# A change to a kernel

A Trainium2 kernel in raw Bass. Each change is traced through the code before it is run; then its result is given, and at the end why.

## The inputs

From the reference program:

~~~python
D_MODEL = 2048
BATCH = 1
SEQ = 256
DEPTH = 2
MIX_WIDTH = D_MODEL
A_HEAD_DIM = 64
A_WIDTH = 3 * D_MODEL // 8
A_Q_HEADS = A_WIDTH // A_HEAD_DIM
A_KV_HEADS = A_Q_HEADS // 3
A_GROUP = A_Q_HEADS // A_KV_HEADS
A_KV_WIDTH = A_KV_HEADS * A_HEAD_DIM
WINDOW = 128
ATTN_BLOCK = 128
ROPE_THETA = 500000.0
ROT_DIM = A_HEAD_DIM // 4
B_WIDTH = D_MODEL // 4
B_CONV_WIDTH = 31
C_HEAD_DIM = 128
C_HEADS = (MIX_WIDTH - A_WIDTH - B_WIDTH) // C_HEAD_DIM
C_WIDTH = C_HEADS * C_HEAD_DIM
C_CONV_WIDTH = 4
CHUNK = 64
EPS = 1e-6
MAX_POS_OFFSET = 4096
COL_SPLITS = (A_WIDTH, A_KV_WIDTH, A_KV_WIDTH, A_WIDTH,
              2 * B_WIDTH, B_WIDTH,
              3 * C_WIDTH, C_HEADS, C_HEADS, C_WIDTH)
IN_COLS = sum(COL_SPLITS)
HEAD_V = 128
N_HEADS_TOTAL = D_MODEL // HEAD_V
DIFF_HEADS = N_HEADS_TOTAL // 2
GLA_HEADS = N_HEADS_TOTAL // 4
RET_HEADS = N_HEADS_TOTAL - DIFF_HEADS - GLA_HEADS
DIFF_QK = HEAD_V // 2
GLA_DK = HEAD_V // 2
GLA_DV = HEAD_V
GLA_TAU = 16.0
def setup_inputs(seed=0):
    out = dict(first_inputs(seed))
    for name, value in second_inputs(seed + 1).items():
        if name != "x":
            out[name + "_2"] = value
    return out
def setup_inputs(seed=0):
    import zlib
    import numpy as np
    out = dict(_drawn_inputs(seed))
    spreads = {}
    factors = {'q_norm_w': 8.0,
     'k_norm_w': 8.0,
     'sinks': 18.779,
     'b_conv_b': 3.23,
     'b_ln_w': 6.011,
     'b_ln_b': 6.714,
     'b_pw_b': 3.665,
     'c_onorm_w': 3.172,
     'gla_gate_b_2': 4.125,
     'head_gain_2': 3.266,
     'ln2_g_2': 3.252,
     'conv_b_2': 3.287,
     'final_g_2': 8.457}
    for name, (base, spread) in spreads.items():
        noise = np.random.default_rng([zlib.crc32(name.encode()), seed]).standard_normal(out[name].shape)
        drawn = base * np.exp(spread * noise) if base else spread * noise
        out[name] = __import__('jax').numpy.asarray(drawn.astype(out[name].dtype))
    for name, factor in factors.items():
        out[name] = (out[name] * factor).astype(out[name].dtype)
    return out
~~~

## The kernel

This version passes the check below. Parts that the changes do not touch are left out, as marked.

~~~python
from contextlib import ExitStack
import math
import numpy as np
import concourse.bass as bass
from concourse import mybir
F32 = mybir.dt.float32
F32R = mybir.dt.float32r
I32 = mybir.dt.int32
ACT = mybir.ActivationFunctionType
ALU = mybir.AluOpType
AX = mybir.AxisListType
MUL, ADD, SUB, MAX, MIN, GE = ALU.mult, ALU.add, ALU.subtract, ALU.max, ALU.min, ALU.is_ge
D, T, IN1, IN2, DFF = 2048, 256, 6668, 6176, 5632
# ... lines 14 to 54 left out
class Steps:
    def __init__(self, sem, names):
        self.sem, self.names = sem, names
# ... lines 58 to 60 left out
    def __call__(self, name):
        assert self.names[self.count] == name, (name, self.names[self.count])
        self.count += 1
        return self.sem, 1
    def at(self, name):
        return self.sem, self.place[name]
class Count:
    def __init__(self, sem):
        self.sem = sem
    def __call__(self):
        return self.sem, 1
    def at(self, n):
        return self.sem, n + 1
# ... lines 74 to 89 left out
def walk(e, chunks):
# ... lines 91 to 127 left out
    for l in range(2):
# ... lines 129 to 131 left out
        for name, _ in C1CH:
# ... lines 133 to 139 left out
    for l in range(2):
# ... lines 141 to 143 left out
        for name, _ in C2CH:
# ... lines 145 to 173 left out
C1CH = [("uba", [(2048, 512)]), ("ubg", [(2560, 512)]), ("ba", [(5888, 12)]), ("qkv0", [(3584, 512)]), ("qkv1", [(4096, 512)]),
        ("qkv2", [(4608, 512)]), ("qa0", [(0, 512)]), ("qa1", [(512, 512)]), ("qkv3", [(5120, 512)]),
        ("qkv4", [(5632, 256), (5900, 256)]), ("zc", [(6156, 512)]), ("va", [(1024, 256), (1792, 256)]),
# ... lines 177 to 183 left out
MERGED = {"1o": [k for _, t in MERGE1 for k in t], "2o": [k for _, t in MERGE2 for k in t]}
# ... lines 185 to 226 left out
def program(nc, a, out):
    with ExitStack() as ctx:
        def sb(name, shape, dt=F32):
            return ctx.enter_context(nc.sbuf_tensor(name, shape, dt))
        def sem(name):
            return ctx.enter_context(nc.semaphore(name))
        def steps(name, names):
            return Steps(sem(name), names)
        def count(name):
            return Count(sem(name))
        T, A, V, G, Y = nc.tensor, nc.scalar, nc.vector, nc.gpsimd, nc.sync
# ... lines 238 to 244 left out
        AR = sb("AR", [128, 16896])
        SM = sb("SM", [128, 768])
        with nc.sbuf_tensor("Zh", [128, 8, 256], F32R) as Zh, nc.sbuf_tensor("Zl", [128, 8, 256], F32R) as Zl:
            pass
        ZA = sb("ZA", [128, 4096])
        ONES = sb("ONES", [128, 128])
        C1 = sb("C1", [128, 1544])
# ... lines 252 to 257 stand in the diff
        ident = C1[:, 0:128]
        UINC = C1[:, 128:256]
        MINC = C1[:, 256:384]
        MS = [C1[:, 384 + 128 * n:512 + 128 * n] for n in range(7)]
        MATT = C1[:, 1280:1536]
        MCAU = C1[:, 1408:1536]
        INVF = C1[:, 1536:1544]
        EPS = SM[:, 766:767]
        def ar(o, *shape, of=AR):
# ... lines 267 to 281 left out
        def bank(b, n=512):
            return PS[:, b, 0:n]
# ... lines 284 to 292 left out
        raw_in = [sem(f"raw_in{i}") for i in range(NRAW)]
        narrow_in = sem("narrow_in")
        raw_at, landed = {}, [0] * NRAW
        for j, (mat, segs, width, row, kp) in enumerate(plan):
# ... lines 297 to 300 left out
                raw_at[j] = narrow_in, 16 * (1 + sum(1 for i in range(j) if plan[i][4] != KP))
        w_hi, w_lo, w_used = count("w_hi"), count("w_lo"), count("w_used")
        x_added = count("x_added")
        p_sq, p_sum, p_rs = count("p_squares"), count("p_sum"), count("p_rstd")
        p_tr, p_gt, p_hi, p_lo = count("p_turned"), count("p_gained"), count("p_hi"), count("p_lo")
# ... lines 306 to 322 stand in the diff
        ea, ep, ed = [], [], []
        for name, _ in C1CH:
            if name in ("qa0", "qa1"):
                ea += [name + ".0", name + ".1"]
            elif name != "ba":
# ... lines 328 to 336 left out
                else:
                    ea += [name + (".cp" if name == "uba" else ".th")]
                    ed += [] if name == "uba" else [name + ".g"]
        e_act, e_pe, e_dve = steps("leave1_act", per_layer(ea)), steps("leave1_pe", per_layer(ep)), steps("leave1_dve", per_layer(ed))
        narrow_names = ["1.0", "1.1", "2.0", "2.1"]
        n_act = steps("narrow_act", [f"{p}.{n}" for p in narrow_names for n in ("copy", "out0", "out1")])
        n_pe = steps("narrow_pe", narrow_names)
# ... lines 344 to 366 left out
        c_act, c_pe, c_dve = steps("c_act", per_layer(ca)), steps("c_pe", per_layer(cp_)), steps("c_dve", per_layer(cd))
        i_lt, i_in, i_out, i_ttm = sem("lt_stored"), sem("base_in"), sem("base_stored"), sem("ttm_in")
        i_pool = steps("base_pool", per_layer(["zero"] + [f"{n}{j}" for j in range(1, 31) for n in ("mul", "add")] + ["one"]))
        b_act = steps("b_act", per_layer(["id0", "id1", "id2", "id3", "sq", "vln", "vrs", "af0", "af1", "af2", "af3", "th",
                                          "pb0", "pb1", "pb2", "pb3"]))
        b_pe = steps("b_pe", per_layer(["mean", "var", "pw0", "pw1"]))
        b_dve = steps("b_dve", per_layer([f"t{j}_{c}" for j in range(30) for c in R4] + ["mu", "cen", "nrm", "si", "out"]))
# ... lines 374 to 393 left out
        a_act, a_pe, a_dve = steps("a_act", per_layer(aa_)), steps("a_pe", per_layer(ap)), steps("a_dve", per_layer(ad))
        fa, fp, fd = [], [], []
        for name, _ in C2CH:
            if name in ("gv", "rv", "dv0", "dv1"):
                fa += [name + ".0", name + ".1"]
            elif name != "ga":
                fa += [name + ".sc0", name + ".sc1"]
                fp += [name + ".tr"]
                fa += [name + ".q", name + ".k0", name + ".k1"] if name == "gqk" else [name + (".th" if name in ("gr", "rg") else ".cp")]
                fd += [name + ".g"] if name in ("gr", "rg") else []
        s_act, s_pe, s_dve = steps("leave2_act", per_layer(fa)), steps("leave2_pe", per_layer(fp)), steps("leave2_dve", per_layer(fd))
# ... lines 405 to 414 left out
        g_act, g_pe, g_dve = steps("gla_act", per_layer(ga_)), steps("gla_pe", per_layer(gp)), steps("gla_dve", per_layer(gd))
# ... lines 416 to 431 left out
        d_act, d_pe, d_dve = steps("diff_act", per_layer(da)), steps("diff_pe", per_layer(dp)), steps("diff_dve", per_layer(dd))
        ra = ["zab", "zexp", "ul"] + [f"e{k}{h}" for h in R4 for k in (1, 2)]
        rp = ["rot0", "rot1"]
        rd = ["z", "u", "c0", "c1", "ur", "cm", "cp", "sp", "lg"] + [f"{n}{h}" for h in R4 for n in ("ge", "le", "ad")]
# ... lines 436 to 440 left out
        r_act, r_pe, r_dve = steps("ret_act", per_layer(ra)), steps("ret_pe", per_layer(rp)), steps("ret_dve", per_layer(rd))
        ups = range(22)
        f_act = steps("up_act", [f"{l}.{c}.{n}" for l in LL for c in ups for n in ("sc0", "sc1", "ct0", "ct1", "ct2", "ct3", "th", "hi")])
        f_pe = steps("up_pe", [f"{l}.{c}.tr" for l in LL for c in ups])
        f_dve = steps("up_dve", [f"{l}.{c}.{n}" for l in LL for c in ups
# ... lines 446 to 448 left out
        def row(lst, src, n):
# ... lines 450 to 452 left out
        for l in LL:
            row(QW, a["q_norm_w"][l], 64)
        for l in LL:
            row(KW, a["k_norm_w"][l], 64)
        for l in LL:
            row(SK, a["sinks"][l], 12)
        for l in LL:
            row(ALG, a["c_a_log"][l], 6)
        for l in LL:
            row(DTB, a["c_dt_bias"][l], 6)
        for l in LL:
            row(LAMP, a["diff_lambda_2"][l].rearrange("a b -> (a b)"), 256)
        for l in LL:
            row(RDL, a["ret_decay_logit_2"][l].rearrange("a b -> (a b)"), 8)
# ... lines 467 to 491 left out
        STAGE = 10752
        def P(key, c=0, n=1):
            return PRM[:, col[key] + c:col[key] + c + n]
        GAIN = [("norm", 0), ("norm", 1), ("ln1", 0), ("ln2", 0), ("ln1", 1), ("ln2", 1)]
        JUNK, NARROW = ar(12288, 512), ar(10240, 256)
# ... lines 497 to 503 stand in the diff
        DT, LT, RV = ar(4608, 12, 128), ar(6144, 12, 128), ar(6144, 12, 128)
        XT, LX = ar(7680, 6, 128), ar(8448, 6, 128)
        KB, AA, TTM = ar(9216, 6, 256), ar(9216, 12, 128), ar(10752, 12, 128)
        NS2 = [ar(9216 + 1024 * i, 1024) for i in (0, 1, 0)]
        NS = [NS2[r // 2][:, 512 * o:512 * o + 512] for r, o in enumerate((0, 1, 1, 0, 0, 1))]
# ... lines 509 to 532 left out
        idb = ident.unsqueeze(1).broadcast_to([128, 4, 128])
# ... lines 534 to 536 left out
        SPZ = [ar(9216 + 1024 * k, 1024) for k in R4]
# ... lines 538 to 565 left out
        def set_free(ch):
# ... lines 567 to 573 left out
            if ch.phase == "2":
                if n in ("gr", "rg"):
                    return s_dve.at(f"{l}.{n}.g")
                return s_act.at(f"{l}.{n}." + ("k1" if n == "gqk" else "1" if n in ("gv", "rv", "dv0", "dv1") else "cp"))
# ... lines 578 to 581 left out
            if n == "qkv4":
                return e_dve.at(f"{l}.{n}.zg")
            return e_act.at(f"{l}.{n}." + ("cp" if n == "uba" else "th")) if n in ("uba", "ubg") else e_dve.at(f"{l}.{n}.g")
# ... lines 585 to 597 left out
        before = {1: chunks["1o", 0, 3], 2: chunks["1o", 1, 3], 3: chunks["2o", 0, 3], 4: chunks["up", 0, 21], 5: chunks["2o", 1, 3]}
        prm_parts, at = [[], []], 0
        for src in prm_rows:
            k, n = 0, src.shape[0]
            while k < n:
                m = min(n - k, 128 - at % 128)
                o = STAGE + 128 * (at // 128)
                prm_parts[at >= 128].append((AR[at % 128:at % 128 + m, o:o + 128], src[k:k + m, :]))
# ... lines 606 to 611 left out
        def pe_program():
# ... lines 613 to 615 left out
            def mm(o, lhs, rhs, start=True, stop=True):
                return T.matmul(o, lhs, rhs, start=start, stop=stop, skip_group_check=True)
# ... lines 618 to 660 left out
            def prepare(r, c):
                if r == 6:
                    return
                if r == 0:
                    for _ in range(2 * c):
                        yield
                    T.wait_ge(x_in[c], 16)
                    if c == 1:
                        T.wait_ge(*u_dve.at("prm0"))
# ... lines 670 to 676 left out
                if r == 0 and c == 0:
                    T.wait_ge(prm0_in, 16 * prm0_loads)
                    tr(PS[:, 7, 0:128], AR[:, STAGE:STAGE + 128]).then_inc(*u_pe("prm0"))
# ... lines 680 to 683 left out
            def set_up():
                for _ in range(8):
                    yield
                T.wait_ge(prm_in, 16 * prm_loads)
                for i, g0 in enumerate((1, 5, 9)):
                    T.wait_ge(*p_gt.at(5 + i))
                    for g in range(g0, min(g0 + 4, groups)):
                        n = min(128, total - 128 * g)
                        o = STAGE + 128 * g
                        ins = tr(PS[:, 5 + i, 128 * (g - g0):128 * (g - g0) + n], AR[0:n, o:o + 128], n)
                    ins.then_inc(*u_pe(f"prm{g0}"))
                    yield
                e.flags.add("prm")
                yield
# ... lines 698 to 707 stand in the diff
                l, n, s = ch.l, ch.name, ch.index % 2
                yield
                T.wait_ge(*act_steps.at(f"{l}.{n}.sc1"))
                for c in R4:
                    for t in R2:
# ... lines 713 to 753 left out
            def mixer_b(l):
# ... lines 755 to 757 left out
                for _ in range(63):
# ... lines 759 to 762 left out
                for c in R4:
                    ins = mm(bank(7, 256), ONES[:, :], ACC[:, c, :], c == 0, c == 3)
# ... lines 765 to 768 left out
                for c in R4:
                    ins = mm(bank(7, 256), ONES[:, :], TB[:, c, :], c == 0, c == 3)
# ... lines 771 to 790 left out
            def mixer_c(l):
# ... lines 792 to 802 left out
                for g in R3:
                    if g == 2:
                        T.wait_ge(*c_dve.at(m("xg")))
                    for p in R4:
                        hh, t = pair_of(g, p)
                        ins = mm(head((5, 6, 4)[g], p), GG[:, t, hh:hh + 1].broadcast_to([128, 128]), UINC)
# ... lines 809 to 816 left out
                for r in range(6):
# ... lines 818 to 822 left out
                    mm(bank(NB[r]), ONES[:, :], NS[r]).then_inc(*c_pe(m(f"nsum{r}")))
                    yield
                yield
                for g in R3:
                    T.wait_ge(*c_act.at(m("nln2")))
                    for p in R4:
                        hh, t = pair_of(g, p)
                        ins = mm(head(4 + g, p), BETA[:, t, hh:hh + 1].broadcast_to([128, 128]), ident)
# ... lines 831 to 857 left out
                for _ in range(15):
# ... lines 859 to 896 left out
                yield from e.until("qkv3", "qkv4")
                for g in R3:
                    T.wait_ge(*c_dve.at(m("iv62")))
                    T.wait_ge(*e_dve.at(f"{l}.qkv4.si"))
# ... lines 901 to 923 left out
                for g in range(4):
                    if g > 0:
                        T.wait_ge(*c_act.at(m(f"hs{g - 1}")))
                        mm(bank(3 + g), ONES[:, :], OSQ[(g - 1) % 2]).then_inc(*c_pe(m(f"hm{g - 1}")))
# ... lines 928 to 1015 left out
            def gla(l):
# ... lines 1017 to 1072 left out
                for g in R2:
                    T.wait_ge(*g_act.at(m(f"gs{g}")))
                    mm(bank(4 + g), ONES[:, :], GSQ[g]).then_inc(*g_pe(m(f"gm{g}")))
                yield
                e.flags.add("gla")
            def diff(l):
# ... lines 1079 to 1081 left out
                for t in range(PLACES):
# ... lines 1083 to 1095 left out
                    if k == 0 and h < 8:
                        T.wait_ge(*s_act.at(f"{l}.dk{h // 4}.cp"))
# ... lines 1098 to 1105 left out
                    for p in R4:
# ... lines 1107 to 1117 left out
                        elif t == OMAT[p]:
                            T.wait_ge(*d_act.at(m(f"os{p}")))
                            mm(bank(5), ONES[:, :], PT[p % 2][:, 1, :]).then_inc(*d_pe(m(f"om{p}")))
# ... lines 1121 to 1123 left out
            def ret(l):
# ... lines 1125 to 1127 left out
                for _ in range(7):
# ... lines 1129 to 1131 left out
                T.wait_ge(*s_act.at(f"{l}.rqk.cp"))
                T.wait_ge(*d_dve.at(m("sb71")))
                for g in R2:
                    mm(bank(6 + g), RO, flat(RQK[:, 2 * g:2 * g + 2, :])).then_inc(*r_pe(m(f"rot{g}")))
                yield
                for g in R2:
# ... lines 1138 to 1157 left out
                    mm(bank(7), ONES[:, :], RSQ).then_inc(*r_pe(m(f"om{g}")))
# ... lines 1159 to 1180 left out
        def act_program():
# ... lines 1182 to 1201 left out
            def prepare(r, c):
                if r == 0:
                    for _ in range(2 * c + 1):
# ... lines 1205 to 1222 left out
                if c == 3:
                    A.wait_ge(*p_sum.at(r))
                    if r == 0:
                        A.wait_ge(*u_dve.at("eps"))
# ... lines 1227 to 1247 left out
            def set_up():
                for _ in range(11):
                    yield
                A.wait_ge(*u_dve.at("clip"))
# ... lines 1252 to 1255 left out
                A.wait_ge(*u_dve.at("ab"))
# ... lines 1257 to 1277 left out
            def tanh_conv(ch, q0, w):
                l, s = ch.l, ch.index % 2
                k = f"{l}.{ch.name}"
                for _ in range(3 if ch.name == "qkv3" else 1):
# ... lines 1282 to 1287 left out
            def leave_first(ch):
# ... lines 1289 to 1301 left out
                turned = [x for x, _ in C1CH if x not in ("ba", "qa0", "qa1")]
# ... lines 1303 to 1311 left out
                yield
                yield
                if l == 0:
                    yield from e.until("prm")
                A.wait_ge(*e_pe.at(k + ".tr"))
# ... lines 1317 to 1323 stand in the diff
                    yield
                elif n == "uba":
                    act(flat(HB), prow(s), ACT.Copy).then_inc(*e_act(k + ".cp"))
                elif n == "ubg":
                    act(TMF, prow(s), ACT.Tanh, scale=0.5).then_inc(*e_act(k + ".th"))
# ... lines 1329 to 1333 left out
            def leave_second(ch):
# ... lines 1335 to 1343 left out
                turned = [x for x, _ in C2CH if x != "ga" and x not in plain]
# ... lines 1345 to 1359 left out
                else:
# ... lines 1361 to 1363 left out
                    act(flat(dst), prow(s), ACT.Copy).then_inc(*s_act(k + ".cp"))
# ... lines 1365 to 1379 left out
            def mixer_b(l):
# ... lines 1381 to 1387 left out
                for _ in range(63):
# ... lines 1389 to 1396 left out
                act(TB[:, 0, :], bank(7, 256), ACT.Ln, bias=EPS, scale=1.0 / 512).then_inc(*b_act(m("vln")))
# ... lines 1398 to 1420 left out
            def mixer_c(l):
# ... lines 1422 to 1426 left out
                if l == 0:
                    A.wait_ge(const_in, 16 * const_loads)
# ... lines 1429 to 1467 left out
                for _ in range(15 + 9):
                    yield
                for g in R3:
                    A.wait_ge(*c_pe.at(m(f"ta{g}")))
                    act(flat(TM[:, 4 * g:4 * g + 4, :]), bank(4 + g), ACT.Copy).then_inc(*c_act(m(f"tm{g}")))
                yield
                for g in R3:
                    A.wait_ge(*c_pe.at(m(f"ia5{g}")))
                    act(flat(AA[:, 4 * g:4 * g + 4, :]), bank(4 + g), ACT.Copy).then_inc(*c_act(m(f"aa5{g}")))
                yield
                yield
                for g in R3:
                    A.wait_ge(*c_pe.at(m(f"tb{g}")))
                    act(flat(TTM[:, 4 * g:4 * g + 4, :]), bank(4 + g), ACT.Copy).then_inc(*c_act(m(f"ttm{g}")))
# ... lines 1482 to 1488 left out
                yield from e.until("qkv3", "qkv4")
                yield
                yield
                for t, step in ((0, "u0"), (1, "u1")):
                    A.wait_ge(*c_pe.at(m(step)))
                    act(U4[:, 0:4, t, :], by128(bank(4 + t)), ACT.Copy).then_inc(*c_act(m(f"ua{t}")))
                    act(U4[:, 4:6, t, :], by128(bank(5 + t, 256)), ACT.Copy).then_inc(*c_act(m(f"ub{t}")))
# ... lines 1496 to 1499 left out
                for g in range(4):
                    if g > 0:
                        A.wait_ge(*c_pe.at(m(f"hm{g - 1}")))
                        act(OSQ[(g - 1) % 2], bank(3 + g), ACT.Ln, bias=EPS, scale=1.0 / 128).then_inc(*c_act(m(f"hl{g - 1}")))
                        A.wait_ge(*c_act.at(m(f"hl{g - 1}")))
                        act(OSQ[(g - 1) % 2], OSQ[(g - 1) % 2], ACT.Exp, scale=-0.5).then_inc(*c_act(m(f"hr{g - 1}")))
                    if g < 3:
# ... lines 1507 to 1509 left out
                        act(OB[g % 2], bank(4 + g), ACT.Copy).then_inc(*c_act(m(f"ho{g}")))
# ... lines 1511 to 1514 left out
            def mixer_a(l):
# ... lines 1516 to 1527 left out
                for _ in range(9):
                    yield
                for c2 in range(5):
                    A.wait_ge(*a_pe.at(m(f"qt{c2}")))
                    act(flat(QT[:, 2 * c2:2 * c2 + 2, :]), bank(7), ACT.Copy).then_inc(*a_act(m(f"qc{c2}")))
# ... lines 1533 to 1535 left out
                for i in range(15):
                    if i == 3:
                        yield from e.until("va")
                    if 0 <= i - 3 < 12:
                        W = 128 + 128 * items[i - 3][0]
                        A.wait_ge(*a_pe.at(m(f"tr{i - 3}")))
                        act(SBUFS[(i - 3) % 4][:, 0:2 * W], bank(6, 2 * W), ACT.Copy).then_inc(*a_act(m(f"tc{i - 3}")))
# ... lines 1543 to 1559 left out
            def gla(l):
# ... lines 1561 to 1568 left out
                z, x, u, _ = SPZ
# ... lines 1570 to 1591 left out
                for g in R2:
                    A.wait_ge(*g_pe.at(m(f"go{g}")))
                    act(GO[g], bank(4 + g), ACT.Copy).then_inc(*g_act(m(f"gh{g}")))
# ... lines 1595 to 1598 left out
                for g in R2:
                    A.wait_ge(*g_pe.at(m(f"gm{g}")))
                    act(GSQ[g], bank(4 + g), ACT.Ln, bias=EPS, scale=1.0 / 128).then_inc(*g_act(m(f"gl{g}")))
# ... lines 1602 to 1605 left out
            def diff(l):
# ... lines 1607 to 1609 left out
                for t in range(PLACES):
# ... lines 1611 to 1622 left out
                    if k == 1 and 2 <= h < 10:
# ... lines 1624 to 1626 left out
                        act(PT[(h - 2) // 2 % 2][:, h % 2, :], bank(4), ACT.Copy).then_inc(*d_act(m(f"pt{h - 2}")))
                    for p in R4:
                        o, sq = PT[p % 2][:, 0, :], PT[p % 2][:, 1, :]
                        if t == PVAT[p] + 1:
                            A.wait_ge(*d_pe.at(m(f"pv{p}")))
                            act(o, bank(5), ACT.Copy).then_inc(*d_act(m(f"oh{p}")))
                            A.wait_ge(*d_act.at(m(f"oh{p}")))
                            act(sq, o, ACT.Square).then_inc(*d_act(m(f"os{p}")))
                        elif t == OMAT[p] + 1:
                            A.wait_ge(*d_pe.at(m(f"om{p}")))
                            act(sq, bank(5), ACT.Ln, bias=EPS, scale=1.0 / 128).then_inc(*d_act(m(f"ol{p}")))
# ... lines 1638 to 1642 left out
            def ret(l):
# ... lines 1644 to 1655 left out
                for hd in R4:
                    if hd > 0:
                        for _ in R3:
# ... lines 1659 to 1671 left out
                for g in R2:
# ... lines 1673 to 1676 left out
                    act(RO_, bank(6), ACT.Copy).then_inc(*r_act(m(f"oh{g}")))
# ... lines 1678 to 1682 left out
                    act(RSQ, bank(7), ACT.Ln, bias=EPS, scale=1.0 / 128).then_inc(*r_act(m(f"ol{g}")))
# ... lines 1684 to 1687 left out
            def leave_up(ch):
                l, c, u = ch.l, ch.name, ch.name % 2
                k = f"{l}.{c}"
                if l == 1 and c == 0:
                    A.dma_start(FG, a["final_g_2"].rearrange("(o n) -> o n", o=1).broadcast_to([128, D])).then_inc(gain_in, 16)
# ... lines 1693 to 1720 left out
        def dve_program():
            e = Engine()
            taken, gained, added = [0], [0], [0]
            tt, ts, stt, cp = V.tensor_tensor, V.tensor_scalar, V.scalar_tensor_tensor, V.tensor_copy
# ... lines 1725 to 1743 left out
            def boot():
                V.memset(EPS, 1e-6).then_inc(*u_dve("eps"))
                V.memset(ONES[:, :], 1.0).then_inc(*u_dve("ones"))
                V.wait_ge(*u_pe.at("prm0"))
                cp(PRM[:, 0:128], PS[:, 7, 0:128]).then_inc(*u_dve("prm0"))
# ... lines 1749 to 1751 left out
            def gain_x(r, c, q, b):
# ... lines 1753 to 1755 left out
                if r == 0:
                    V.wait_ge(*u_dve.at("prm0"))
                gain = P(GAIN[r], k0, 2).unsqueeze(2).broadcast_to([128, 2, 256])
                tt(GT[:, k0:k0 + 2, :], two(PS[:, b, :]), gain, MUL).then_inc(*p_gt())
                gained[0] += 1
            def prepare(r, c):
                if r == 6:
# ... lines 1763 to 1766 left out
                    tt(XN[:, :, o], X[:, :, o], FG[:, o].unsqueeze(1).broadcast_to([128, 2, 512]), MUL).then_inc(*x_gained())
# ... lines 1768 to 1770 left out
                for _ in range(2 * c + 1 if r == 0 else 2):
# ... lines 1772 to 1787 left out
            def set_up():
                for _ in range(8):
                    yield
                for i, g0 in enumerate((1, 5, 9)):
                    n = min(total, 128 * g0 + 512) - 128 * g0
                    V.wait_ge(*u_pe.at(f"prm{g0}"))
                    cp(PRM[:, 128 * g0:128 * g0 + n], PS[:, 5 + i, 0:n]).then_inc(*u_dve(f"prm{g0}"))
                    yield
                V.wait_ge(*u_dve.at("prm9"))
                i = 0
                for l in LL:
                    for key, c, n in (("bcw", 0, 124), ("ccw", 0, 72), ("bpb", 0, 4), ("on", 0, 1), ("hg", 8, 8)):
                        ts(P((key, l), c, n), P((key, l), c, n), 0.5, None, MUL).then_inc(*u_dve(f"half{i}"))
                        i += 1
                PF, ang, kq, ab = SM[:, 0:2], SM[:, 8:24], SM[:, 24:40], SM[:, 40:56]
                V.wait_ge(const_in, 16 * const_loads)
                cp(PF, POS.bitcast(I32)).then_inc(*u_dve("pf"))
                V.wait_ge(*u_dve.at("pf"))
                for t in R2:
                    ts(ang[:, 8 * t:8 * t + 8], INVF, PF[:, t:t + 1], None, MUL).then_inc(*u_dve(f"an{t}"))
                V.wait_ge(*u_dve.at("an1"))
                ts(kq, ang, float(np.float32(1 / (2 * math.pi))), None, MUL).then_inc(*u_dve("kq0"))
                V.wait_ge(*u_dve.at("kq0"))
                ts(kq, kq, 12582912.0, None, ADD).then_inc(*u_dve("kq1"))
                V.wait_ge(*u_dve.at("kq1"))
                ts(kq, kq, -12582912.0, None, ADD).then_inc(*u_dve("kq2"))
# ... lines 1814 to 1816 left out
                for k, part in enumerate((c_a, c_b, c_c)):
                    V.wait_ge(*u_dve.at("kq2" if k == 0 else f"red{k - 1}"))
                    stt(ang, kq, -part, ang, MUL, ADD).then_inc(*u_dve(f"red{k}"))
                lim = 3.1415925
                V.wait_ge(*u_dve.at("red2"))
                ts(ang, ang, lim, -lim, MIN, MAX).then_inc(*u_dve("clip"))
                e.flags.add("prm")
                yield
# ... lines 1825 to 1833 stand in the diff
                yield
                yield
                e.flags.add(ch.name)
            def gate(ch, t0, n, o, act_steps, dve_steps, th, name):
                l, s = ch.l, ch.index % 2
# ... lines 1839 to 1902 left out
            def mixer_b(l):
# ... lines 1904 to 1907 left out
                for j in range(30):
                    d = 30 - j
                    for c in R4:
                        if j == 0:
                            V.wait_ge(*b_act.at(m(f"id{c}")))
                        else:
                            V.wait_ge(*b_dve.at(m(f"t{j - 1}_{c}")))
                        stt(ACC[:, c, d:256], HB[:, c, 0:256 - d], P(("bcw", l), 4 * j + c), ACC[:, c, d:256],
                            MUL, ADD).then_inc(*b_dve(m(f"t{j}_{c}")))
# ... lines 1917 to 1922 left out
                ts(TB[:, 0, :], bank(7, 256), 1.0 / 512, None, MUL).then_inc(*b_dve(m("mu")))
                V.wait_ge(*b_dve.at(m("mu")))
                tt(ACC, ACC, TB[:, 0, :].unsqueeze(1).broadcast_to([128, 4, 256]), SUB).then_inc(*b_dve(m("cen")))
# ... lines 1926 to 1929 left out
                tt(ACC, ACC, TB[:, 0, :].unsqueeze(1).broadcast_to([128, 4, 256]), MUL).then_inc(*b_dve(m("nrm")))
# ... lines 1931 to 1946 left out
            def mixer_c(l):
# ... lines 1948 to 1951 left out
                V.wait_ge(const_in, 16 * const_loads)
                tt(Z, BA[:, :, 6:12], DTB[l].unsqueeze(1).broadcast_to([128, 2, 6]), ADD).then_inc(*c_dve(m("z")))
# ... lines 1954 to 1974 left out
                stt(GG, GG, -1.0, NEA.unsqueeze(1).broadcast_to([128, 2, 6]), MUL, MUL).then_inc(*c_dve(m("g")))
                yield
                V.wait_ge(*c_pe.at(m("gs")))
                cp(GC, PS[:, 4, 0:16].rearrange("p (t n) -> p t n", n=8)[:, :, 0:6]).then_inc(*c_dve(m("gc")))
                V.wait_ge(*c_dve.at(m("gc")))
                tt(XG, PS[:, 4, 16:22], GC[:, 0, :], SUB).then_inc(*c_dve(m("xg")))
# ... lines 1981 to 1987 stand in the diff
                        hh, t = pair_of(g, p)
                        ps = head((5, 6, 4)[g], p)
                        stt(DT[:, 4 * g + p, :], ps, GC[:, t, hh:hh + 1], MINC, SUB, ADD).then_inc(*c_dve(m(f"dt{g}{p}")))
                        if t == 1:
                            ts(XT[:, hh, :], ps, XG[:, hh:hh + 1], None, ADD).then_inc(*c_dve(m(f"xt{g}{p // 2}")))
# ... lines 1993 to 2005 left out
                for g in R3:
                    V.wait_ge(*c_pe.at(m(f"kbm{g}")))
                    V.wait_ge(*c_dve.at(m("nq5")))
                    tt(flat(KB[:, 2 * g:2 * g + 2, :]), flat(Q[:, 6 + 2 * g:8 + 2 * g, :]), bank(4 + g), MUL).then_inc(*c_dve(m(f"kb{g}")))
                    yield
                for g in R3:
# ... lines 2012 to 2015 left out
                    stt(LT[:, 4 * g:4 * g + 4, :], by128(bank(b)), -1.0, dt, MUL, MUL).then_inc(*c_dve(m(f"lt{g}")))
                    V.wait_ge(*c_pe.at(m(f"kq{g}")))
                    V.wait_ge(*c_dve.at(m(f"lt{g}")))
                    tt(dt, by128(bank(b2)), dt, MUL).then_inc(*c_dve(m(f"it{g}")))
                    yield
                for g in R3:
                    pv, xt = by128(bank(4 + g)), XT[:, 2 * g:2 * g + 2, :]
# ... lines 2023 to 2028 left out
                for _ in range(15 + 2):
                    yield
                for g in R3:
                    V.wait_ge(*c_pe.at(m(f"it5{g}")))
                    pred(TM[:, 4 * g:4 * g + 4, :], LOWER.bitcast(I32).unsqueeze(1).broadcast_to([128, 4, 128]),
                         by128(bank(4 + g))).then_inc(*c_dve(m(f"im5{g}")))
# ... lines 2035 to 2037 left out
                for g in R3:
                    V.wait_ge(*c_pe.at(m(f"iu6{g}")))
                    cp(TTM[0:64, 4 * g:4 * g + 4, 64:128], PS[0:64, 4 + g, 0:256].rearrange("p (a b) -> p a b", b=64)).then_inc(*c_dve(m(f"iv6{g}")))
                yield
                yield from e.until("qkv3", "qkv4")
# ... lines 2043 to 2052 left out
                tt(RV4[:, 0:4, 1, :], RV4[:, 0:4, 1, :], by128(bank(6)), SUB).then_inc(*c_dve(m("ra")))
                tt(RV4[:, 4:6, 1, :], RV4[:, 4:6, 1, :], by128(bank(4, 256)), SUB).then_inc(*c_dve(m("rb")))
# ... lines 2055 to 2069 left out
            def mixer_a(l):
# ... lines 2071 to 2079 left out
                for t in R2:
                    qv = QK[:, t, :].rearrange("p (h d) -> p h d", d=64)
                    tt(qv, qv, KSS[:, 16 * t:16 * t + 16].unsqueeze(2).broadcast_to([128, 16, 64]), MUL).then_inc(*a_dve(m(f"qn{t}")))
                    yield
                for t in R2:
# ... lines 2085 to 2087 left out
                    tt(qh, qh, QW[l].unsqueeze(1).broadcast_to([128, 12, 64]), MUL).then_inc(*a_dve(m(f"qw{t}")))
                    tt(kh, kh, KW[l].unsqueeze(1).broadcast_to([128, 4, 64]), MUL).then_inc(*a_dve(m(f"kw{t}")))
                    yield
                V.wait_ge(*u_act.at("cos"))
                for t in R2:
                    hv = QK[:, t, :].rearrange("p (h d) -> p h d", d=64)
                    x1, x2 = hv[:, :, 0:8], hv[:, :, 8:16]
                    cs = COST[:, 8 * t:8 * t + 8].unsqueeze(1).broadcast_to([128, 16, 8])
                    sn = SINT[:, 8 * t:8 * t + 8].unsqueeze(1).broadcast_to([128, 16, 8])
# ... lines 2097 to 2108 left out
                for _ in range(5):
# ... lines 2110 to 2112 left out
                for i in range(15):
                    if i == 3:
                        yield from e.until("va")
                    if i < 12:
# ... lines 2117 to 2119 left out
                        mask = (MATT if t else MCAU).unsqueeze(1).broadcast_to([128, 2, W])
# ... lines 2121 to 2129 left out
                    if 0 <= i - 1 < 12:
# ... lines 2131 to 2137 left out
                        tt(s3, s3, ARS[b].unsqueeze(2).broadcast_to([128, 2, W]), MUL).then_inc(*a_dve(m(f"nm{i - 1}")))
                    if 0 <= i - 3 < 12:
                        t, h0 = items[i - 3]
                        V.wait_ge(*a_pe.at(m(f"pv{i - 3}")))
                        ts(OA[:, h0 // 2, 128 * t:128 * t + 128], bank(7, 128), 0.5, None, MUL).then_inc(*a_dve(m(f"gt{i - 3}")))
# ... lines 2143 to 2153 left out
            def gla(l):
# ... lines 2155 to 2157 left out
                V.wait_ge(const_in, 16 * const_loads)
# ... lines 2159 to 2171 left out
                cp(flat(GAT[0:16, :, :]), PS[0:16, 4, :]).then_inc(*g_dve(m("gatc")))
# ... lines 2173 to 2209 left out
                tt(both, GQ.unsqueeze(1).broadcast_to([128, 2, 512]), DECAY[0], MUL).then_inc(*g_dve(m("qa")))
                V.wait_ge(*g_pe.at(m("dg")))
                blocks = bass.AP(tensor=AT.tensor, offset=AT.offset, ap=[AT.ap[0], [384, 8], [1, 128]])
                stt(blocks, PS[:, 4:6, :].rearrange("p b (x n) -> p (b x) n", n=128), 2.0,
                    ident.unsqueeze(1).broadcast_to([128, 8, 128]), MUL, MUL).then_inc(*g_dve(m("at")))
                V.wait_ge(c2_in, 16 * (l + 1))
                yield
                def grow(d, n):
# ... lines 2218 to 2221 left out
                    tt(run, run, dec.unsqueeze(3).broadcast_to([128, 2, 256 // s, s]), MUL).then_inc(*g_dve(m(f"{('right', 'left')[d]}{n}")))
                for i in range(22):
# ... lines 2224 to 2229 left out
                    for d in R2:
# ... lines 2231 to 2233 left out
                        if n == 7:
                            V.wait_ge(*g_pe.at(m("sc17")))
                            cp(AT[:, :, 384 * d - 256 * d + 128:384 * d - 256 * d + 256],
# ... lines 2237 to 2243 left out
                        pred(into, mask.unsqueeze(1).broadcast_to([128, 8, 64 // s, s]),
# ... lines 2245 to 2260 left out
            def diff(l):
# ... lines 2262 to 2266 left out
                for t in range(PLACES):
# ... lines 2268 to 2282 left out
                    if k in (1, 2) and h < 8:
                        q = k - 1
                        s3, mx = two(SC[h % 2][:, q, :]), MX[h % 2][q]
                        bias = BI[:, h, 128 - 128 * q:384 - 128 * q].unsqueeze(1).broadcast_to([128, 2, 256])
# ... lines 2287 to 2304 left out
            def ret(l):
# ... lines 2306 to 2322 left out
                tt(RC, RC, RE, ADD).then_inc(*r_dve(m("cp")))
                V.wait_ge(*r_dve.at(m("cp")))
# ... lines 2325 to 2328 left out
                for h in R4:
                    for _ in range(4 if h == 0 else 3):
# ... lines 2331 to 2338 left out
                co, si = CO.unsqueeze(1).broadcast_to([128, 2, 256]), SI.unsqueeze(1).broadcast_to([128, 2, 256])
                for g in R2:
                    src = RQK[:, 2 * g:2 * g + 2, :]
                    V.wait_ge(*r_pe.at(m(f"rot{g}")))
                    tt(two(TP[:, g, :]), two(bank(6 + g)), si, MUL).then_inc(*r_dve(m(f"sn{g}")))
# ... lines 2344 to 2403 left out
        def pool_program():
            for dst, src in prm_parts[1]:
                G.dma_start(dst, src).then_inc(prm_in, 16)
            G.dma_start(C1[:, 128:1544], a["c1"][:, 128:1544]).then_inc(const_in, 16)
            G.dma_start(POS.bitcast(I32), a["positions"][0].rearrange("(t p) -> p t", p=128),
                        allow_slow_non_contiguous=True).then_inc(const_in, 16)
            for o, src, n in rowloads:
                G.dma_start(PB[:, o:o + n], src.rearrange("(o n) -> o n", o=1).broadcast_to([128, n])).then_inc(const_in, 16)
            G.dma_start(HOT, a["c4"]).then_inc(hot_in, 16)
            G.dma_start(RB, a["rel_bias_2"]).then_inc(hot_in, 16)
            def narrow(phase, l, name):
                j = chunks[phase, l, name].end
                mat, segs, width, row, kp = plan[j]
                src = mat[128 * row:128 * (row + kp), segs[0][0]:segs[0][0] + width].rearrange("(k p) n -> p k n", p=128)
                G.dma_start(raw_view(j).rearrange("p (k n) -> p k n", k=kp), src).then_inc(narrow_in, 16)
            def base(l):
                def m(s):
                    return f"{l}.{s}"
                G.wait_ge(*c_dve.at(m("lt2")))
                for b in R4:
                    at = slice(32 * b, 32 * b + 32)
                    G.dma_start(lt_scr[12 * b:12 * b + 12].rearrange("p j i -> j p i"), LT[at, :, at]).then_inc(i_lt, 16)
                G.memset(TTM, 0.0).then_inc(*i_pool(m("zero")))
                G.wait_ge(i_lt, 64 * (l + 1))
                G.dma_start(BASE, lt_scr[:, :, :]).then_inc(i_in, 16)
                G.wait_ge(i_in, 16 * (l + 1))
                for j in range(1, 31):
                    n = 31 - j
                    t = BTMP[:, 0:j * n].rearrange("p (c i) -> p c i", i=n)
                    if j > 1:
                        G.wait_ge(*i_pool.at(m(f"add{j - 1}")))
                    G.tensor_tensor(t, BASE[:, 0:j, j:j + 1].broadcast_to([48, j, n]), BASE[:, j:j + 1, j + 1:32].broadcast_to([48, j, n]),
                                    MUL).then_inc(*i_pool(m(f"mul{j}")))
                    G.wait_ge(*i_pool.at(m(f"mul{j}")))
                    G.tensor_tensor(BASE[:, 0:j, j + 1:32], BASE[:, 0:j, j + 1:32], t, ADD).then_inc(*i_pool(m(f"add{j}")))
                G.memset(ZA[0:48, 3072:4096:33], 1.0).then_inc(*i_pool(m("one")))
                G.wait_ge(*i_pool.at(m("one")))
                G.dma_start(base_scr[:, :, :], BASE).then_inc(i_out, 16)
                G.wait_ge(i_out, 16 * (l + 1))
                for b in R4:
                    at = slice(32 * b, 32 * b + 32)
                    G.dma_start(TTM[at, :, at], base_scr[12 * b:12 * b + 12].rearrange("p c i -> c p i")).then_inc(i_ttm, 16)
            for l in LL:
                if l > 0:
                    G.wait_ge(*p_lo.at(8 * l))
# ... lines 2449 to 2457 stand in the diff
            for l in LL:
                G.wait_ge(*p_lo.at(8 * (2 + 2 * l)))
                narrow("2", l, "ga")
                G.wait_ge(*p_sum.at(2 + 2 * l))
                G.dma_start(MB, a["c2"]).then_inc(c2_in, 16)
                for d in R2:
                    G.dma_start(GW[0:16, d, :], a["gla_gate_w_2"][l, d]).then_inc(gate_in, 16)
                    G.dma_start(GW[16:17, d, :], a["gla_gate_b_2"][l, d:d + 1, :]).then_inc(gate_in, 16)
                if l == 0:
                    G.wait_ge(scr_in, 128)
                G.wait_ge(*g_dve.at(f"{l}.pa17"))
                for h in range(8):
                    src = bass.AP(tensor=scr, offset=h * 128 * 512 + 127, ap=[[511, 128], [1, 384]])
                    G.dma_start(BI[:, h, :], src).then_inc(bias_in, 16)
                G.wait_ge(*g_dve.at(f"{l}.gg11"))
                G.dma_start(AR[:, 13568:15360], a["c3"]).then_inc(c3_in, 16)
        def sp_program():
# ... lines 2475 to 2478 left out
            for j, (mat, segs, width, row, kp) in enumerate(plan):
# ... lines 2480 to 2486 left out
                for c0, n in segs:
                    src = mat[128 * row:128 * (row + kp), c0:c0 + n].rearrange("(k p) n -> p k n", p=128)
# ... lines 2489 to 2499 left out
        def _(eng):
            pe_program()
        @block.scalar
        def _(eng):
            act_program()
        @block.vector
        def _(eng):
            dve_program()
        @block.gpsimd
        def _(eng):
            pool_program()
        @block.sync
        def _(eng):
# ... lines 2513 to 2517 left out
def kernel(**inputs):
# ... lines 2519 to 2522 left out
    for name, arr in list(((n, inputs[n]) for n in _INS)) + list(shape_constants().items()):
        arr = np.ascontiguousarray(arr)
        arrays[f"in_{name}"] = arr
        aps[name] = nc.dram_tensor(f"in_{name}", arr.shape, mybir.dt.from_np(arr.dtype), kind="ExternalInput").ap()
    out = nc.dram_tensor("out_0", (1, T, D), F32, kind="ExternalOutput").ap()
# ... lines 2528 to 2530 left out
~~~

## The check

Each version is built for the chip and then run in the instruction-level simulator with its race detector on. The run must end, and the outputs must be finite and agree with the reference within bounds. A version can fail by a data race, a semaphore race, a deadlock, NaN or inf, wrong values, a read of memory that it has not written, or a refusal by the build. The simulator fills memory that was never written with NaN and refuses most reads of bytes that still belong to an earlier tile.

## Change 1, to the kernel above

~~~diff
--- before.py
+++ after.py
@@ -252,6 +252,7 @@
         PRM = sb("PRM", [128, 1258])
         PB = sb("PB", [128, 864])
         PS = ctx.enter_context(nc.psum_tensor("PS", [128, 8, 512], F32))
+        row_scr = nc.dram_tensor("row_scratch", [8, 512], F32, kind="Internal")
         scr = nc.dram_tensor("bias_scratch", [8, 128, 512], F32, kind="Internal")
         lt_scr = nc.dram_tensor("lt_scratch", [48, 32, 32], F32, kind="Internal")
         base_scr = nc.dram_tensor("base_scratch", [48, 32, 32], F32, kind="Internal")
@@ -306,17 +307,17 @@
         m_hi, m_lo = count("merged_hi"), count("merged_lo")
         ident_in, prm0_in, prm_in = sem("ident_in"), sem("prm0_in"), sem("prm_in")
         x_in = [sem(f"x{c}_in") for c in range(4)]
-        const_in, hot_in, scr_in = sem("const_in"), sem("hot_in"), sem("scr_in")
+        const_in, hot_in, scr_in, rows_out = sem("const_in"), sem("hot_in"), sem("scr_in"), sem("rows_stored")
         pw_in, lower_in, c2_in, gate_in, c3_in, bias_in = [sem(n + "_in") for n in ("pw", "lower", "c2", "gate", "c3", "bias")]
         gain_in, stored, x_gained = sem("gain_in"), sem("stored"), count("x_gained")
         p_table, n_dve, n_act2 = count("p_table"), count("normed_dve"), count("normed_act")
         LL = range(2)
         R4, R3, R2 = range(4), range(3), range(2)
-        u_pe = steps("setup_pe", ["prm0", "prm1", "prm5", "prm9"] + [f"row{h}" for h in range(8)])
+        u_pe = steps("setup_pe", ["prm0", "prm1", "prm5", "prm9", "rows"])
         u_act = steps("setup_act", ["sin", "abs", "cos"])
         u_dve = steps("setup_dve", ["eps", "ones", "prm0", "prm1", "prm5", "prm9"] + [f"half{i}" for i in range(10)]
                       + ["pf", "an0", "an1", "kq0", "kq1", "kq2", "red0", "red1", "red2", "clip", "ab"]
-                      + [f"row{h}" for h in range(8)])
+                      + ["rows"])
         def per_layer(names):
             return [f"{l}.{n}" for l in LL for n in names]
         conv4, conv2 = ["qkv0", "qkv1", "qkv2", "qkv3"], ["qkv4"]
@@ -497,7 +498,7 @@
         SS = SM[:, 64:72].rearrange("p (t c) -> p t c", t=2)
         RSTD = SM[:, 72:74]
         HOT, RB = AR[0:32, 4096:4608], AR[0:32, 4608:4616]
-        BIASROW = [AR[:, 5120 + 512 * h:5632 + 512 * h] for h in range(8)]
+        BIASROWS = AR[0:8, 5120:5632]
         lam0 = [0.8 - 0.6 * math.exp(-0.3 * l) for l in LL]
         Q = ar(0, 18, 256)
         TM, UU = ar(0, 12, 128), ar(1536, 12, 128)
@@ -698,10 +699,8 @@
                 yield
                 T.wait_ge(hot_in, 32)
                 T.wait_ge(*u_dve.at("prm9"))
-                for h in range(8):
-                    if h > 1:
-                        T.wait_ge(*u_dve.at(f"row{h - 2}"))
-                    mm(bank(4 + h % 2), RB[:, h:h + 1].broadcast_to([32, 128]), HOT).then_inc(*u_pe(f"row{h}"))
+                mm(PS[0:8, 4, :], RB, HOT).then_inc(*u_pe("rows"))
+                for _ in range(8):
                     yield
                 e.flags.add("set up")
             def leave_turn(ch, act_steps, pe_steps, done):
@@ -1317,7 +1316,7 @@
                 if n in conv4 + conv2:
                     q0, w = 4 * int(n[3]), 4 if n in conv4 else 2
                     if l == 0:
-                        A.wait_ge(*u_dve.at("row7" if n == "qkv4" else "half9"))
+                        A.wait_ge(*u_dve.at("rows" if n == "qkv4" else "half9"))
                     for c in range(w):
                         act(Q[:, q0 + c, :], ptile(s, c), ACT.Copy, scale=P(("ccw", l), 54 + q0 + c)).then_inc(*e_act(f"{k}.k{c}"))
                     e.gens.append(tanh_conv(ch, q0, w))
@@ -1825,9 +1824,10 @@
                 V.wait_ge(*u_act.at("abs"))
                 ts(ab, ab, -1.0, float(np.float32(math.pi / 2)), MUL, ADD).then_inc(*u_dve("ab"))
                 yield
-                for h in range(8):
-                    V.wait_ge(*u_pe.at(f"row{h}"))
-                    cp(BIASROW[h], bank(4 + h % 2)).then_inc(*u_dve(f"row{h}"))
+                yield
+                V.wait_ge(*u_pe.at("rows"))
+                cp(BIASROWS, PS[0:8, 4, :]).then_inc(*u_dve("rows"))
+                for _ in range(7):
                     yield
                 e.flags.add("set up")
             def leave_narrow(ch):
@@ -1981,7 +1981,7 @@
                 yield
                 V.wait_ge(*c_dve.at(m("xg")))
                 if l == 0:
-                    V.wait_ge(scr_in, 128)
+                    V.wait_ge(rows_out, 16)
                 for g in R3:
                     V.wait_ge(*c_pe.at(m(f"dm{g}")))
                     for p in R4:
@@ -2449,9 +2449,13 @@
                 narrow("1", l, "ba")
                 G.dma_start(LOWER, a["c2"][:, 640:768]).then_inc(lower_in, 16)
                 if l == 0:
+                    G.wait_ge(*u_dve.at("rows"))
+                    G.dma_start(row_scr[:, :], BIASROWS).then_inc(rows_out, 16)
+                    G.wait_ge(rows_out, 16)
                     for h in range(8):
-                        G.wait_ge(*u_dve.at(f"row{h}"))
-                        G.dma_start(scr[h], BIASROW[h]).then_inc(scr_in, 16)
+                        if h > 0:
+                            G.wait_ge(scr_in, 16 * h)
+                        G.dma_start(scr[h], row_scr[h:h + 1, :].broadcast_to([128, 512])).then_inc(scr_in, 16)
                 base(l)
                 G.wait_ge(*c_pe.at(f"{l}.o2"))
                 G.dma_start(PW, a["b_pw_w"][l].rearrange("(c p) n -> p c n", p=128)).then_inc(pw_in, 16)
~~~

### Trace

1. The hunks in order.
- DRAM: `row_scr`, [8, 512] F32, Internal.
- Semaphores: `rows_out` is added. The step lists of `u_pe` and `u_dve` lose `row0..row7` and gain one `rows`.
- SBUF: `BIASROW` (eight views, AR columns 5120 to 9216, 128 partitions) becomes `BIASROWS = AR[0:8, 5120:5632]`.
- PE `set_up`: eight matmuls on banks 4 and 5 become one into `PS[0:8, 4, :]`, followed by eight yields.
- ACT: the wait for `qkv4` at l = 0 changes from `row7` to `rows`.
- DVE `set_up`: eight copies become one, with the yields adjusted.
- DVE `mixer_c`: `scr_in` 128 becomes `rows_out` 16.
- Pool: one store to `row_scr`, then eight broadcast DMAs from DRAM to DRAM, each waiting for the one before.

2. Step names. `Steps.__call__` asserts that increments follow the list. PE issues `prm0`, then `prm1`, `prm5`, `prm9`, then `rows`: five names, five increments. DVE's list ends `clip`, `ab`, `rows`, and the code issues `ab` and then `rows`. No printed line still names `row{h}`. Closed.

3. The matmul: `mm(PS[0:8, 4, :], RB, HOT)`. RB is AR[0:32, 4608:4616], so the stationary operand is [32, 8]; HOT is [32, 512]. Is the product the right one? The Trainium skill's TensorE page gives `lhsT.T @ rhs`, here [8, 32] by [32, 512], which is [8, 512]. Row h is sum over k of RB[k, h] * HOT[k, n]. The old matmul put that same sum on all 128 partitions through a broadcast column. The output is 512 fp32, one bank, starting at partition 0. Both operands arrive under `T.wait_ge(hot_in, 32)`: Pool's two loads, `HOT` and `RB`, give 16 each. Values and legality hold.

4. Bank 4 before the write. The old h = 0 matmul also wrote bank 4 at this slot, after the same `hot_in` and `prm9` waits. The new one writes a subset of those partitions at the same place in PE's order, so no earlier reader of bank 4 is newly exposed. `start=True` clears bits only in quadrant 0 of bank 4, less than before.

5. Bank 4 after the write. PE has lost the waits on `row0` to `row5`. Can PE overwrite bank 4 before the DVE copy reads it? In the old code the last read of bank 4 was `row6`, and PE waited only up to `row5` inside the loop, so any later PE writer of bank 4 needed an order beyond `row6` from elsewhere. In DVE's order the new copy sits at the second slot, where `row1` was, ahead of the old `row6`. An order that covered `row6` therefore covers the new read too. One printed case is `gs`: DVE's `gc` reads it in bank 4, from decay values DVE makes long after `set_up`. The intermediate PE lines are left out. Bank 5 has lost accesses and gained none.

6. Yield counts. PE: old, eight matmuls each followed by a yield; new, one matmul and eight yields. DVE after `ab`: old 1 + 8 = 9; new 1 + 1 + 7 = 9. The flag `set up` is raised at the same slot on each engine, so the interleaving of the other generators stays. DVE's wait on PE's `rows` stands at the old `row1` slot, while the matmul stands at PE's old `row0` slot, so DVE waits for something earlier than it did there. No new cycle.

7. The copy: `cp(BIASROWS, PS[0:8, 4, :])` reads 8 partitions by 512, all written by step 3's matmul, and waits `u_pe.at("rows")`. Source and destination are both [8, 512]. The destination, columns 5120:5632, touches neither RB (4608:4616) nor HOT (4096:4608), and it was inside old `BIASROW[0]`. Closed.

8. ACT overwriting HOT. For `qkv4`, q0 = 16 and w = 2, so `Q[:, 16..17, :]` covers AR columns 4096 to 4608, exactly HOT. Is PE's read finished? ACT waits DVE's `rows`, which DVE reaches only after PE's `rows`, attached to the matmul. `half9` precedes `rows` in DVE's list, so the scaled `ccw` parameters are covered too. Closed by `A.wait_ge(*u_dve.at("rows" ...))`.

9. DT over BIASROWS. `DT = ar(4608, 12, 128)` spans 4608 to 6144 and contains both BIASROWS and RB. The reader outstanding is Pool's store to `row_scr`. DVE passes `V.wait_ge(rows_out, 16)` before the first `stt(DT[...])`. `rows_out` has one increment of 16 in the program, and the DMA page says the full 16 means all data has landed, so the source was read. XT (7680 up) and LT (6144 up) lay under the old rows but no longer overlap any source: the eight later DMAs read DRAM. DVE no longer needs `scr_in`. RB was read before `rows`, which precedes this on DVE itself.

10. Pool store and reads back. `G.wait_ge(*u_dve.at("rows"))`, store, `G.wait_ge(rows_out, 16)`, then the broadcasts. The DMA page warns that two DMAs on one queue are not ordered, and that a dependent DMA must be issued after a wait on the first's semaphore; that wait is present. All 8 * 512 elements of `row_scr` are written before any read.

11. The broadcasts. h = 0: no wait, source `row_scr[0:1, :]` broadcast to [128, 512], destination `scr[0]`. h = 1 waits for 16, h = 4 for 64, h = 7 for 112. With only one in flight, no wait can be met by parts of two transfers. The total is 128. The source repeats with step 0, which the DMA page permits; the destination names each element once. Both sides are F32, so there is no cast. The outer dimension is 128 and the runs are 2 KiB, about 8 data descriptors per engine, far from any limit.

12. Readers of `scr`. Pool at l = 0 keeps `G.wait_ge(scr_in, 128)` before building `src` from offset h * 65536 + 127 with step 511. scr[h, p, n] still equals row h at n for all p, so `BI` gets the same numbers.

13. Deadlock. Pool now waits for its own DMAs before `base(0)`. The longest wait, 112, needs seven transfers already issued. DVE waits for `rows_out` before `lt2`; Pool issues that store before it waits for `lt2` in `base`. The store depends only on DVE's `rows`, earlier in DVE's order. No cycle. `narrow` and the LOWER load stay ahead as before.

14. Weighing. No fault is found. The riskiest new access is DVE's write of DT over the bytes the store reads, closed by `V.wait_ge(rows_out, 16)`. The DRAM read back is closed by Pool's own `G.wait_ge(rows_out, 16)`. What remains is an ordering in unprinted PE lines that leaned on the removed waits; step 5 makes that unlikely for bank 4. The forecast is a pass.

Verdict before the run: it passes the check (chance of passing: 91 in 100).

### Result

The version passed the check. It also gave the right result on a Trainium2 chip.

## Why change 1 passed

A near version failed with a semaphore race:

~~~text
SemaphoreRace: Pool (I-28437) waits for semaphore $126 scr_in >= 16, which can be met by Pool (I-28434) (incremented it to 16) and also by Pool (I-28435) (incremented it to 32): on hardware the wait may pass after either.
~~~

From that version to this one:

~~~diff
--- before.py
+++ after.py
@@ -2454,6 +2454,6 @@
                     G.wait_ge(rows_out, 16)
                     for h in range(8):
-                        if h > 1:
-                            G.wait_ge(scr_in, 16 * (h - 1))
+                        if h > 0:
+                            G.wait_ge(scr_in, 16 * h)
                         G.dma_start(scr[h], row_scr[h:h + 1, :].broadcast_to([128, 512])).then_inc(scr_in, 16)
                 base(l)
~~~

The easiest place to break was Pool's chain of nine DMAs. The store of `BIASROWS` must land before `row_scr` is read back, and `G.wait_ge(rows_out, 16)` ensures it. By the DMA page, issue order on a queue does not order such a pair, but the full completion count does. DVE's `V.wait_ge(rows_out, 16)` likewise keeps `DT` (columns 4608 to 6144) off the store's source (5120 to 5632).

The eight broadcasts share `scr_in`. Here trip h waits for `16 * h`, the total of every transfer issued so far, so one is in flight at a time. In the near version trip h = 2 waited for 16 with two transfers issued. The message names that wait: `scr_in >= 16`, which I-28434 or I-28435 can meet, likely the h = 0 and h = 1 broadcasts.

The deciding rule comes from the message, and the DMA page agrees: increments of two DMAs in flight on one semaphore mix, so an intermediate value does not show which has landed. The final wait for 128 equals the whole total, 8 * 16, and is not ambiguous. The version's result on the chip was right. The near version on a chip: not run.

The trace in hindsight. Step 11 decided it: one broadcast in flight, each wait equal to all increments issued (16 at h = 1, 112 at h = 7, 128 in all). Steps 9 and 10 close the two uses of `rows_out`. Step 5 rested partly on left-out PE lines: the removed waits on `row0` to `row5` might have protected a later write of bank 4. The clean run with the race detector settles that doubt for the simulator, and the chip's right result shows no harm in that run.

To carry over. When several DMAs in a loop increment one semaphore and later trips wait on it, check that each wait equals the total of all increments issued so far, or that every increment it leaves out is ordered after those it counts; and when data goes through a DRAM scratch, check for a completion wait between the store and the read back.
